# Transformer layer with differential attention, gated delta-rule branch and feed-forward network

A Trainium2 kernel in raw Bass, and a series of changes to it. Each change is traced through the code, then its result is given.

Weights stream through four `raw` slots. SyncE loads a chunk, ScalarE or GpSimd makes its high part `whi`, GpSimd subtracts to make `wlo`, and TensorE accumulates three products per slice in a PSUM bank. A prologue loads parameters, normalises `x_tok`, transposes it through the banks of `IN_BANKS`, and splits it into `hn_hi` and `hn_lo`. TensorE, ScalarE and VectorE then each run a `turn` per head, which interleaves the delta-rule scan of one head with the attention of the next and with projection gemms that fill TensorE's gaps; mixing, feed-forward and embedding parts follow. Counting semaphores order everything: `arrived`, `high_ready`, `low_ready`, `product_ready` and `bank_free` for the weight stream, and named ones for the other buffers. The helpers `done` and `link` also make the issuing engine wait for its own instruction.

## The inputs

The reference program's inputs, by name, type and shape:

~~~text
x: float32 [1, 512, 1024]
p: float32 [1, 1, 512, 256]
w_in: float32 [1, 1024, 9232]
attn_norm: float32 [1, 1024]
qnorm_a: float32 [1, 64]
knorm_a: float32 [1, 64]
lam_a: float32 [1, 4, 64]
subln_a: float32 [1, 128]
rel_bias: float32 [32, 8]
conv_b: float32 [1, 4, 3072]
a_log_b: float32 [1, 8]
dt_bias_b: float32 [1, 8]
onorm_b: float32 [1, 128]
w_br_a: float32 [1, 1024, 1024]
w_br_b: float32 [1, 1024, 1024]
w_out: float32 [1, 1024, 1024]
ffn_norm: float32 [1, 1024]
w_up: float32 [1, 1024, 5632]
conv_ff: float32 [1, 3, 5632]
conv_ff_bias: float32 [1, 5632]
w_down: float32 [1, 2816, 1024]
ple_norm: float32 [1, 1024]
w_ple_gate: float32 [1, 1024, 1024]
w_ple_proj: float32 [1, 256, 1024]
~~~

## The kernel

This version passes the check below. Parts that the changes do not touch are left out, as marked.

~~~python
import math
from contextlib import ExitStack
import numpy as np
import concourse.bass as bass
from concourse import mybir
F32 = mybir.dt.float32
F32R = mybir.dt.float32r
ALU = mybir.AluOpType
ACT = mybir.ActivationFunctionType
AX_X = mybir.AxisListType.X
P = 128
T = 512
NT = T // P
D = 1024
KD = D // P
H = 8
HEAD = 64
LEVELS = (1, 2, 4, 8, 16, 32, 64)
NL = len(LEVELS)
STEPS = ((3, 2, 1, 1, 2), (2,) * 6, (1, 1, 1, 1, 1, 1), (3, (1, 1), (1, 1), (1, 1), (1, 1)), (4, 8))
STEPS_LEAD = ((8, 1, 1, 1, 2), (1,) * 6, (1, 1, 1, 1, 1, 1), (2, (1, 1), (1, 1), (1, 1), (1, 1)), (4, 6))
STEPS_LATE = ((4, 2, 1, 1, 2), (2,) * 6, (0, 0, 0, 0, 0, 0), (2, (1, 0), (1, 0), (1, 0), (1, 0)), (0, 0))
STEPS_LAST = ((4, 4, 4, 2, 2), (3,) * 6, (3, 3, 3, 3, 3, 3), (3, (1, 1), (1, 1), (1, 1), (1, 1)), (0, 0))
FF = 2816
KF = FF // P
PLE = 256
KP = PLE // P
PIECE = 2
EPS = 1e-6
NEG = -1e30
LAM_INIT = 0.8 - 0.6 * math.exp(0.0)
COLS = {"qa": 0, "ka": D, "va": 2 * D, "qb": 3 * D, "kb": 4 * D, "vb": 5 * D, "zb": 6 * D,
        "ba": 7 * D, "g0": 7 * D + 16, "g1": 8 * D + 16}
C_ID, C_FLIP, C_CUM, C_HALF, C_ONES, C_MASK, C_LEVEL, C_HOT = 0, 1, 2, 3, 4, 5, 6, 13
CONST_COLS = C_HOT * P + 384
LINE = 384
PA_ATTN, PA_FFN, PA_PLE, PA_CONV, PA_QN, PA_KN, PA_SUB, PA_ON = 0, 8, 16, 24, 120, 121, 122, 123
PA_TAP = (128, 128 + 44, 256)
PA_FBIAS = 256 + 44
# ... lines 40 to 42 left out
    def put(n, a):
        c[:, n * P:(n + 1) * P] = a
# ... lines 45 to 77 left out
    def at(self, n, turn=0):
        turn, n = turn + n // len(self.slots), n % len(self.slots)
        s, b = self.slots[n], self.banks[n]
        return Chunk(turn * len(self.slots) + (self.first + n), s,
                     turn * self.slots.count(s) + (self.slot0.get(s, 0) + self.slots[:n].count(s) + 1),
                     b, turn * self.banks.count(b) + (self.bank0.get(b, 0) + self.banks[:n].count(b)))
TURN = ("qb", "kb", "vb", "zb", "qa", "ka", "va")
LEAD = ("qb", "kb", "vb", "qa", "ka", "va")
LATE = ("qb", "kb", "vb", "zb")
LAST = ("zb",)
HEAD_BANKS = (1, 0, 2)
AHEAD = {"qa": 2, "ka": 2, "va": 2, "qb": 1, "kb": 1, "vb": 1, "zb": 0}
# ... lines 90 to 93 left out
        def heads(n):
            k = self.count - 4
            return Segment(self, 1, [(self.count + i) % 4 for i in range(n)], [HEAD_BANKS[(k + i) % 3] for i in range(n)])
# ... lines 97 to 113 left out
FFN_PARTS = (8, 8, 6)
FFN_FIRST = (0, 8, 16)
FFN_ORDER = (("up", 0), ("up", 1), ("down", 0), ("up", 2), ("down", 1), ("down", 2))
FFN_HALF = (0, 1, 0)
def build(nc, x, p, w_in, attn_norm, qnorm_a, knorm_a, lam_a, subln_a, rel_bias, conv_b, a_log_b,
# ... lines 119 to 122 left out
    with ctx:
        def sb(name, shape, dt=F32, stack=ctx):
            return stack.enter_context(nc.sbuf_tensor(name, shape, dt))
        sems = {}
        def sem(name):
            if name not in sems:
                sems[name] = ctx.enter_context(nc.semaphore(name))
            return sems[name]
# ... lines 131 to 138 left out
        def const(n):
            return sq[:, n * P:(n + 1) * P]
# ... lines 141 to 209 left out
        bank = [ctx.enter_context(nc.psum_tensor(f"bank{b}", [P, T], F32)) for b in range(8)]
        def tiles(b):
            return bank[b][:, :].rearrange("p (t c) -> p t c", c=P)
        def lane(a, n, odd):
            return a.rearrange("p (b two m) -> p b two m", two=2, m=LEVELS[n])[:, :, odd, :]
# ... lines 215 to 218 left out
        dram_line = nc.dram_tensor("bias_line", (H, LINE), F32, kind="Internal").ap()
        w_in0, w_up0, w_down0, gate0, proj0 = w_in[0], w_up[0], w_down[0], w_ple_gate[0], w_ple_proj[0]
        bra0, brb0, wout0 = w_br_a[0], w_br_b[0], w_out[0]
        ss0, rs0, lam_s, nlam, gq8, gsub, alexp = (sm[:, 0:4], sm[:, 4:8], sm[:, 8:10], sm[:, 10:11],
                                                   sm[:, 11:12], sm[:, 12:13], sm[:, 16:24])
        lnx = sm[:, 24:28]
        (G_B, G_A, G_BETA, G_G, G_CUM, G_SUM, G_NEG, G_EXP, G_BEG, G_KD, G_T, G_U) = range(12)
        def gt(n):
            return gates[:, n, :, :]
        def gcols(n, h):
            return gates[:, n, :, bass.ds(h, 1)]
        def dyn(t, i):
            return t[:, bass.ds(i, 1), :].rearrange("p a t -> p (a t)")
        def col(n, i=None):
            return pt[:, n:n + 1] if i is None else pt[:, bass.ds(i + n, 1)]
        arrived = [sem(f"w_arrived{s}") for s in range(4)]
        high_ready, low_ready, product_ready = sem("w_high"), sem("w_low"), sem("product")
        bank_free = [sem(f"bank_read{b}") for b in range(4)]
        block = ctx.enter_context(nc.Block())
        IN_BANKS = (3, 4, 5, 1, 2, 7)
        @block.sync
        def _(sp):
            def load(c, w, col0, k=KD, row0=0):
                if not isinstance(c.number, int):
                    split = sp.to_reg(c.number - 3)
                    sp.wait_ge(sem("consts_in"), 16)
                    sp.wait_ge(low_ready, split)
                elif c.number > 3:
                    sp.wait_ge(low_ready, c.number - 3)
                src = w[row0:row0 + k * P, bass.ds(col0, P)].rearrange("(k p) n -> p k n", p=P)
                sp.dma_start(raw[c.slot][:, 0:k, :], src).then_inc(arrived[c.slot], 16)
            for t in range(NT):
                sp.dma_start(x_tok[:, t, :], x[0, t * P:(t + 1) * P, :]).then_inc(sem(f"x_in{t}"), 16)
                if t == 0:
                    sp.dma_start(sq[:, :], consts[:, 0:C_HOT * P]).then_inc(sem("consts_in"), 16)
            load(stream.ba.at(0), w_in0, COLS["ba"])
            sp.dma_start(hot[:, :], consts[0:33, C_HOT * P:]).then_inc(sem("small_in"), 16)
            sp.dma_start(tab[0:32, :], rel_bias).then_inc(sem("small_in"), 16)
            load(stream.first.at(0), w_in0, COLS["qa"])
            sp.dma_start(lamr[:, :, :], lam_a[0].partition_broadcast(P)).then_inc(sem("small_in"), 16)
            sp.dma_start(alog[:, :], a_log_b[0].partition_broadcast(P)).then_inc(sem("small_in"), 16)
            sp.dma_start(dtb[:, :], dt_bias_b[0].partition_broadcast(P)).then_inc(sem("small_in"), 16)
            for n, name in enumerate(("ka", "va")):
                load(stream.first.at(1 + n), w_in0, COLS[name])
# ... lines 263 to 267 left out
            for n, name in enumerate(LEAD):
                load(stream.lead.at(n), w_in0, COLS[name] + (AHEAD[name] - 1) * P)
            for h in range(H - 2):
                for n, name in enumerate(TURN):
# ... lines 272 to 314 left out
        def _(pool):
            def split(c, k=KD):
                pool.wait_ge(high_ready, c.number + 1)
                for k0 in range(0, k, PIECE):
                    ks = slice(k0, min(k0 + PIECE, k))
                    ins = pool.tensor_tensor(wlo[c.slot][:, ks, :], raw[c.slot][:, ks, :],
                                             whi[c.slot][:, ks, :].bitcast(F32), ALU.subtract)
                ins.then_inc(low_ready, 1)
            def both(c):
                if isinstance(c.number, int):
                    come, multiplied = c.arrival * 16, c.number - 3
                else:
                    come, multiplied = pool.to_reg(c.arrival * 16), pool.to_reg(c.number - 3)
                    pool.wait_ge(sem("consts_in"), 16)
                pool.wait_ge(arrived[c.slot], come)
                if not isinstance(multiplied, int) or multiplied > 0:
                    pool.wait_ge(product_ready, multiplied)
                pool.tensor_copy(whi[c.slot][:, :, :], raw[c.slot][:, :, :]).then_inc(high_ready, 1)
                split(c)
            for c in [stream.ba.at(0)] + [stream.first.at(n) for n in range(3)] + [stream.lead.at(n) for n in range(6)]:
                both(c)
            for h in range(H - 2):
                for n in range(7):
                    both(stream.heads[h].at(n))
            for n in range(4):
                both(stream.late.at(n))
            both(stream.last.at(0))
            for n in range(8 + 3):
                both(stream.mix_a.at(n))
            split(stream.mix_a.at(8 + 3))
            for n in range(12, 16):
                split(stream.mix_a.at(n))
            segments = [(stream.mix_b, [KD] * 4), (stream.out, [KD] * 4)]
            for name, part in FFN_ORDER:
                if name == "up":
                    segments.append((stream.up[part], [KD] * 4))
                else:
                    segments.append((stream.down[part], [FFN_PARTS[part]] * 4))
            segments.append((stream.ple, [KD, KP] * 2))
            for seg, ks in segments:
                with pool.Fori(0, seg.turns) as n:
                    for q in range(4):
                        split(seg.at(q, n), ks[q])
        @block.tensor
        def _(pe):
            for name in ("a_turned", "a_scores"):
                pe.sem_inc(sem(name), 1)
            def gemm(c, x_hi, x_lo, k=KD, x0=0, more=None, ready=None):
                pe.wait_ge(low_ready, c.number + 1)
                if not isinstance(c.uses, int) or c.uses > 0:
                    pe.wait_ge(bank_free[c.bank], c.uses)
                acc = bank[c.bank][:, :]
                for i in range(k):
                    if ready is not None:
                        pe.wait_ge(sem(ready[0]), ready[1] + i + 1)
                    for n, (w, xx) in enumerate(((whi, x_hi), (whi, x_lo), (wlo, x_hi))):
                        last = i == k - 1 and n == 2
                        mm = pe.matmul(acc, w[c.slot][:, i, :], xx[:, x0 + i, :],
                                       start=(i == 0 and n == 0), stop=last)
                    if i < k - 1:
                        yield
                if more is not None:
                    mm = more(acc)
                mm.then_inc(product_ready, 1)
# ... lines 379 to 384 left out
                def __init__(self, *gens):
                    self.gens = list(gens)
                def step(self, n=1):
                    for _ in range(n):
                        while self.gens:
                            try:
                                next(self.gens[0])
                                break
                            except StopIteration:
                                self.gens.pop(0)
                def rest(self):
                    while self.gens:
                        self.step()
            pe.wait_ge(sem("consts_in"), 16)
            pe.wait_ge(sem("params_in"), 16 * 13)
            pe.wait_ge(sem("small_in"), 16 * 5)
            pe.wait_ge(sem("tab_set"), 1)
            pe.transpose(bank[7][:, 0:124], prow[0:124, 0, :], ident[0:124, 0:124])
            pe.transpose(bank[7][:, P:P + 88], prow[0:88, 1, :], ident[0:88, 0:88])
            pe.transpose(bank[7][:, 2 * P:2 * P + 88], prow[0:88, 2, :], ident[0:88, 0:88]).then_inc(sem("params_T"), 1)
            pe.matmul(bank[6][0:H, 0:LINE], tab[:, :], hot[:, :], start=True, stop=True).then_inc(sem("line_mm"), 1)
            pe.wait_ge(sem("pt_ready"), 1)
            for t in range(NT):
                pe.wait_ge(sem("x_normed"), t + 1)
                for c in range(len(IN_BANKS)):
                    mm = pe.transpose(bank[IN_BANKS[c]][:, t * P:(t + 1) * P], x_tok[:, t, c * P:(c + 1) * P], ident)
                    if t == NT - 1:
                        mm.then_inc(sem("x_T"), 1)
            for c in range(len(IN_BANKS), KD):
                pe.wait_ge(sem("h_split"), c - len(IN_BANKS) + 1)
                for t in range(NT):
                    mm = pe.transpose(bank[IN_BANKS[c % len(IN_BANKS)]][:, t * P:(t + 1) * P], x_tok[:, t, c * P:(c + 1) * P], ident)
                mm.then_inc(sem("x_T"), 1)
            run(gemm(stream.ba.at(0), hn_hi, hn_lo, ready=("h_split", 0)))
            run(gemm(stream.first.at(0), hn_hi, hn_lo), gemm(stream.first.at(1), hn_hi, hn_lo))
            pe.wait_ge(sem("ba_copied"), 1)
# ... lines 421 to 435 left out
            def qk_sum(h, n, c):
                pe.wait_ge(sem("a_sq"), h * 2 + (n + 1))
                pe.matmul(bank[c.bank][:, :], half, sqr[n][:, :], start=True, stop=True).then_inc(sem("a_sum"), 1)
# ... lines 439 to 462 left out
            def attend(h):
                pe.wait_ge(sem("a_wT"), h * 4 + 4)
                pe.wait_ge(sem("va_ready"), h + 1)
                for t in range(NT):
                    mm = pe.matmul(bank[3][:, t * P:T], va[:, t * P:(t + 1) * P], wT[:, t, t * P:T],
                                   start=(t == 0), stop=(t == NT - 1), skip_group_check=True)
                mm.then_inc(sem("a_out"), 1)
            def b_sum(h, n):
# ... lines 471 to 473 left out
                else:
                    pe.wait_ge(sem("b_ln"), h * 2 + 1)
                pe.matmul(bank[6][:, :], ones, sqb[n][:, :], start=True, stop=True).then_inc(sem("b_sum"), 1)
            def rows(h, plane, done):
                for t in range(NT):
                    mm = pe.transpose(tiles(6)[:, t, :], gates[:, plane, t, h:h + 1].to_broadcast([P, P]), ident)
                mm.then_inc(sem(done), 1)
            def ob_sum(h):
                pe.wait_ge(sem("ob_sq"), h + 1)
                pe.matmul(bank[5][:, :], ones, sqo[:, :], start=True, stop=True).then_inc(sem("ob_sum"), 1)
            def turn(h, at, fill, delta=True, attention=True, more_a=True, steps=STEPS):
# ... lines 485 to 524 left out
                for n in range(1, NL):
# ... lines 526 to 544 left out
                    if n == 1 and delta:
# ... lines 546 to 549 left out
                        mm.then_inc(sem("vb_T"), 1)
                    if n in (2, 4) and attention:
                        turn_w(a, n // 2)
                        f.step(1)
                        scores(a, n // 2 + 1)
                    if n == 3 and attention:
                        if delta:
                            pe.wait_ge(sem("turned_read"), h + 1)
                        rows(a, G_CUM, "g_rows")
                    if n == 4 and attention:
                        pe.wait_ge(sem("g_rows_read"), a + 1)
                        pe.wait_ge(sem("eg"), a + 1)
                        rows(a, G_BETA, "b_rows")
                    if n in (5, 6) and attention:
                        b_sum(a, n - 5)
                if delta:
# ... lines 566 to 578 left out
                for t in range(NT):
                    ts = slice(t * P, (t + 1) * P)
                    if delta and t > 0:
                        pe.wait_ge(sem("state"), h * 3 + t)
                        pe.matmul(tiles(7)[:, t, :], wt_[:, t, :], state[:, :], start=False, stop=True,
                                  skip_group_check=True).then_inc(sem("ws"), 1)
                        pe.matmul(bank[6][:, ts], state[:, :], qeg[:, t, :], start=True, stop=False, skip_group_check=True)
                    f.step(scan[1 + t][0])
                    if delta:
                        pe.wait_ge(sem("vnew"), h * NT + (t + 1))
                        if t == 0:
                            pe.wait_ge(sem("w_copied"), h + 1)
                        if t < NT - 1:
                            pe.matmul(bank[5][:, 0:P], kdec[:, t, :], us[:, t, :], start=True, stop=True).then_inc(sem("kv"), 1)
                        if t == 0 and attention:
                            pe.wait_ge(sem("b_ln"), a * 2 + 2)
                        mm = pe.matmul(bank[6][:, ts], us[:, t, :], at_[:, t, :], start=(t == 0), stop=True, skip_group_check=True)
                        if t == NT - 1:
                            mm.then_inc(sem("ob_mm"), 1)
                    f.step(scan[1 + t][1])
                    if t == 0 and attention:
                        attend(a)
                    if t == 2 and attention:
                        pe.wait_ge(sem("oa_sq"), a + 1)
                        pe.matmul(bank[4][:, :], ones, pr[1][:, :], start=True, stop=True).then_inc(sem("oa_sum"), 1)
                for n, name in enumerate(("qa", "ka")):
                    f.step(late[n])
                    if more_a:
                        qk_sum(h + 2, n, at(name))
                f.rest()
            def fill_of(seg, names, h=0):
                return [gemm(seg.at(n, h), hn_hi, hn_lo) for n in range(len(names))]
            def place(seg, names, h=0):
                return lambda name: seg.at(names.index(name), h)
            turn(-1, place(stream.lead, LEAD), fill_of(stream.lead, LEAD), delta=False, steps=STEPS_LEAD)
            for h in range(H - 2):
                turn(h, place(stream.heads[h], TURN), fill_of(stream.heads[h], TURN))
            turn(H - 2, place(stream.late, LATE), fill_of(stream.late, LATE), more_a=False, steps=STEPS_LATE)
            pe.wait_ge(sem("oa_done"), H + 1)
            fill = [gemm(stream.last.at(0), hn_hi, hn_lo)]
            for n in range(2):
                fill += [gemm(stream.mix_a.at(q, n), hn_hi, hn_lo) for q in range(2)]
                fill += [gemm(stream.mix_a.at(2 + q, n), oa_hi, oa_lo, ready=("o_split", 0) if n + q == 0 else None)
                         for q in range(2)]
            turn(H - 1, None, fill, attention=False, more_a=False, steps=STEPS_LAST)
            ob_sum(H - 1)
            def mix(seg, n, hi, lo, ready=None):
# ... lines 626 to 682 left out
            def ple(n, q):
                run(gemm(stream.ple.at(2 * q, n), hn_hi, hn_lo))
                run(gemm(stream.ple.at(2 * q + 1, n), p_hi, p_lo, KP))
# ... lines 686 to 694 left out
        def _(act):
            act.sem_inc(sem("a_exp"), 1)
            def done(ins, name, value):
                ins.then_inc(sem(name) if isinstance(name, str) else name, 1)
                act.wait_ge(sem(name) if isinstance(name, str) else name, value)
            def rsqrt(dst, src, scale, names, value):
                done(nc.scalar.activation(dst, src, ACT.Ln, bias=sm[:, 28:29], scale=scale), names[0], value)
                done(nc.scalar.activation(dst, dst, ACT.Exp, scale=-0.5), names[1], value)
            def high(c):
                act.wait_ge(arrived[c.slot], c.arrival * 16)
                if not isinstance(c.number, int) or c.number > 3:
                    act.wait_ge(product_ready, c.number - 3)
                done(nc.scalar.activation(whi[c.slot][:, :, :], raw[c.slot][:, :, :], ACT.Copy), high_ready, c.number + 1)
            act.preload_act_table_set("natural_log_exp_and_others")
            rows = [
                (0, PA_ATTN, attn_norm[0].rearrange("(r c) -> r c", c=P)),
                (0, PA_FFN, ffn_norm[0].rearrange("(r c) -> r c", c=P)),
                (0, PA_PLE, ple_norm[0].rearrange("(r c) -> r c", c=P)),
                (0, PA_CONV, conv_b[0].rearrange("j (r c) -> (j r) c", c=P)),
                (0, PA_SUB, subln_a),
                (0, PA_ON, onorm_b),
                (1, 0, conv_ff[0, 0:2].rearrange("j (r c) -> (j r) c", c=P)),
                (2, 0, conv_ff[0, 2:3].rearrange("j (r c) -> (j r) c", c=P)),
                (2, 2 * KF, conv_ff_bias[0].rearrange("(r c) -> r c", c=P)),
            ]
            for plane, row, src in rows:
                act.dma_start(prow[row:row + src.shape[0], plane, :], src).then_inc(sem("params_in"), 16)
            for half_ in range(2):
                for row, src in ((PA_QN, qnorm_a), (PA_KN, knorm_a)):
                    act.dma_start(prow[row:row + 1, 0, half_ * 64:half_ * 64 + 64], src).then_inc(sem("params_in"), 16)
            act.wait_ge(sem("eps_set"), 1)
            for t in range(NT):
                act.wait_ge(sem(f"x_in{t}"), 16)
                done(nc.scalar.activation(junk[:, :], x_tok[:, t, :], ACT.Square, accum_out=ss0[:, t:t + 1]),
                     "x_sq", t + 1)
                done(nc.scalar.activation(lnx[:, t:t + 1], ss0[:, t:t + 1], ACT.Ln, bias=sm[:, 28:29], scale=1.0 / D),
                     "x_ln", t + 1)
                done(nc.scalar.activation(rs0[:, t:t + 1], lnx[:, t:t + 1], ACT.Exp, scale=-0.5), "x_r", t + 1)
            act.wait_ge(sem("pt_ready"), 1)
            for c in range(KD):
                act.wait_ge(sem("x_T"), c + 1)
                done(nc.scalar.activation(hn_hi[:, c, :], bank[IN_BANKS[c % len(IN_BANKS)]][:, :], ACT.Copy,
                                          scale=pt[:, PA_ATTN + c:PA_ATTN + c + 1]), "h_high", c + 1)
            def prep_qk(h, n, c):
                dst = (qa_raw, ka_raw)[n]
                act.wait_ge(product_ready, c.number + 1)
                act.wait_ge(sem("qka_ready"), h * 2 + 1)
                done(nc.scalar.activation(dst[:, :], bank[c.bank][:, :], ACT.Copy), "qka_raw", h * 2 + (n + 1))
                done(nc.scalar.activation(sqr[n][:, :], dst[:, :], ACT.Square), "a_sq", h * 2 + (n + 1))
            def prep_r(h, n, c):
                act.wait_ge(sem("a_sum"), h * 2 + (n + 1))
                done(nc.scalar.activation(sqr[n][:, :], bank[c.bank][:, :], ACT.Ln, bias=sm[:, 28:29], scale=1.0 / 64),
                     bank_free[c.bank], c.uses + 1)
                done(nc.scalar.activation(sqr[n][:, :], sqr[n][:, :], ACT.Exp, scale=-0.5), "a_r", h * 2 + (n + 1))
            def prep_v(h, c):
                act.wait_ge(product_ready, c.number + 1)
                done(nc.scalar.activation(va_raw[:, :], bank[c.bank][:, :], ACT.Copy), bank_free[c.bank], c.uses + 1)
                act.sem_inc(sem("va_raw"), 1)
            def v_copy(h):
                act.wait_ge(sem("va_T"), h + 1)
                done(nc.scalar.activation(va[:, :], bank[4][:, :], ACT.Copy), "va_ready", h + 1)
            act.wait_ge(sem("lam_sum"), 1)
            done(nc.scalar.activation(lam_s, lam_s, ACT.Exp), "lam_exp", 1)
            done(nc.scalar.activation(alexp, alog[:, :], ACT.Exp), "a_exp0", 1)
            prep_qk(0, 0, stream.first.at(0))
            def plane(n):
                return gates[:, n, :, :].rearrange("p t h -> p (t h)")
            act.wait_ge(sem("ba_planes"), 2)
            done(nc.scalar.activation(plane(G_BETA), plane(G_B), ACT.Exp, scale=-1.0), "beta_exp", 1)
            done(nc.scalar.activation(plane(G_T), plane(G_A), ACT.Abs), "soft", 1)
            done(nc.scalar.activation(plane(G_U), plane(G_T), ACT.Exp, scale=-1.0), "soft", 2)
            done(nc.scalar.activation(plane(G_T), plane(G_U), ACT.Ln, bias=sm[:, 29:30]), "soft", 3)
            prep_qk(0, 1, stream.first.at(1))
            prep_v(0, stream.first.at(2))
            act.wait_ge(sem("g_cum"), 1)
            done(nc.scalar.activation(plane(G_EXP), plane(G_CUM), ACT.Exp), "g_exp", 1)
            act.wait_ge(sem("g_rest"), 1)
            done(nc.scalar.activation(plane(G_KD), plane(G_T), ACT.Exp), "g_kd", 1)
            prep_r(0, 0, stream.first.at(0))
            prep_r(0, 1, stream.first.at(1))
            def softmax(h, i):
                w = (i + 1) * P
                act.wait_ge(sem("a_nmax"), h * 4 + (i + 1))
                act.wait_ge(sem("a_turned"), h * 4 + i + 1)
                for j in range(2):
                    done(nc.scalar.activation(pr[j][:, 0:w], bank[3 + j][:, 0:w], ACT.Exp,
                                              bias=ast[:, 2 + j:3 + j], scale=-1.0, accum_out=ast[:, 4 + j:5 + j]),
                         "a_exp", h * 8 + (2 * i + j + 1) + 1)
            def keep_w(h, i):
# ... lines 784 to 786 left out
            taken = [0]
            def link(ins):
                taken[0] += 1
                done(ins, "scalar_step", taken[0])
            def sigmoid(s, made, value):
                link(nc.scalar.activation(s, s, ACT.Ln, bias=sm[:, 29:30]))
                done(nc.scalar.activation(s, s, ACT.Exp, scale=-1.0), made, value)
            def first_tap(h, n, c):
                act.wait_ge(product_ready, c.number + 1)
# ... lines 796 to 801 left out
                done(nc.scalar.activation((qb, kb, vb)[n][:, :], bank[c.bank][:, :], ACT.Copy,
                                          scale=col(PA_CONV + 72 + 8 * n, h)), f"tap{n}", h + 1)
            def silu_exp(h, n):
                s = silu[n % 2][:, :]
                act.wait_ge(sem(f"b_conv{n}"), h + 1)
                if n == 0 and h > 0:
                    act.wait_ge(sem("vb_ready"), h)
                if n == 1 and h > 1:
                    act.wait_ge(sem("zb_ready"), h - 1)
                if n == 2:
                    act.wait_ge(sem("b_silu"), h * 2 + 1)
                link(nc.scalar.activation(s, (qb, kb, vb)[n][:, :], ACT.Exp, scale=-1.0))
                sigmoid(s, f"b_sigmoid{n}", h + 1)
            def gate_z(h, c, attention):
# ... lines 816 to 826 left out
            def square_b(h, n):
                act.wait_ge(sem("b_silu"), h * 2 + (n + 1))
                done(nc.scalar.activation(sqb[n][:, :], (qb, kb)[n][:, :], ACT.Square), "b_sq", h * 2 + (n + 1))
            def ob_r(h):
                act.wait_ge(sem("ob_sum"), h + 1)
                rsqrt(sqo[:, :], bank[5][:, :], 1.0 / P, ("ob_sum_read", "ob_r"), h + 1)
            def turn(h, at, delta=True, attention=True, more_a=True):
                a = h + 1
                if not attention:
# ... lines 836 to 922 left out
            def place(seg, names, h=0):
                return lambda name: seg.at(names.index(name), h)
# ... lines 925 to 999 left out
        def _(dve):
# ... lines 1001 to 1005 left out
            def done(ins, name, value):
                ins.then_inc(sem(name) if isinstance(name, str) else name, 1)
                dve.wait_ge(sem(name) if isinstance(name, str) else name, value)
            def link(ins):
                links[2] += 1
                ins.then_inc(sem("vector_step"), 1)
                dve.wait_ge(sem("vector_step"), links[0] + links[2])
            def section():
                links[0], links[2] = links[0] + links[2], 0
# ... lines 1015 to 1023 left out
            V = nc.vector
            done(V.memset(sm[:, 28:29], EPS), "eps_set0", 1)
            done(V.memset(sm[:, 29:30], 1.0), "eps_set", 1)
            done(V.memset(tab[32:33, :], NEG), "tab_set", 1)
            dve.wait_ge(sem("params_T"), 1)
            link(V.tensor_copy(pt[:, 0:124], bank[7][:, 0:124]))
            link(V.tensor_copy(pt[:, P:P + 88], bank[7][:, P:P + 88]))
            done(V.tensor_copy(pt[:, 2 * P:2 * P + 88], bank[7][:, 2 * P:2 * P + 88]), "pt_ready", 1)
            dve.wait_ge(sem("line_mm"), 1)
            done(V.tensor_copy(line[:, :], bank[6][0:H, 0:LINE]), "line_ready", 1)
            for t in range(NT):
                dve.wait_ge(sem("x_r"), t + 1)
                done(V.tensor_scalar(x_tok[:, t, :], x_tok[:, t, :], rs0[:, t:t + 1], None, ALU.mult), "x_normed", t + 1)
            for c in range(KD):
                dve.wait_ge(sem("h_high"), c + 1)
                done(V.scalar_tensor_tensor(out=hn_lo[:, c, :], in0=bank[IN_BANKS[c % len(IN_BANKS)]][:, :],
                                            scalar=pt[:, PA_ATTN + c:PA_ATTN + c + 1],
                                            in1=hn_hi[:, c, :].bitcast(F32), op0=ALU.mult, op1=ALU.subtract),
                     "h_split", c + 1)
            dve.wait_ge(sem("small_in"), 16 * 5)
            link(V.tensor_tensor(lamp[:, :, :], lamr[:, 0:4:2, :], lamr[:, 1:4:2, :], ALU.mult))
            done(V.tensor_reduce(lam_s, lamp[:, :, :], AX_X, ALU.add), "lam_sum", 1)
            dve.wait_ge(sem("lam_exp"), 1)
            link(V.tensor_scalar(nlam, lam_s[:, 1:2], lam_s[:, 0:1], -LAM_INIT, ALU.subtract, ALU.add))
            link(V.tensor_scalar(gq8, pt[:, PA_QN:PA_QN + 1], -(64 ** -0.5), None, ALU.mult))
            link(V.tensor_scalar(gsub, pt[:, PA_SUB:PA_SUB + 1], 1.0 - LAM_INIT, None, ALU.mult))
            c = stream.ba.at(0)
            dve.wait_ge(product_ready, c.number + 1)
            link(V.tensor_copy(ba_sb[:, :], bank[c.bank][0:16, :]))
            done(V.tensor_copy(ba_sb[:, 0:1], ba_sb[:, 0:1]), "ba_copied", 1)
            dve.sem_inc(bank_free[c.bank], 1)
            dve.wait_ge(sem("ba_T"), 1)
            turned = bank[5][:, 0:64].rearrange("p (t c) -> p t c", c=16)
            done(V.tensor_copy(gt(G_B), turned[:, :, 0:H]), "ba_planes", 1)
            dve.wait_ge(sem("a_exp0"), 1)
            done(V.tensor_tensor(gt(G_A), turned[:, :, H:2 * H],
                                 dtb[:, :].unsqueeze(1).to_broadcast([P, NT, H]), ALU.add), "ba_planes", 2)
            for n in range(H // 2):
                dve.wait_ge(sem("bias_mm"), n + 1)
                done(V.tensor_copy(bias[:, 2 * n:2 * n + 2, :].rearrange("p a b -> p (a b)"), bank[6 + n % 2][:, :]),
                     "bias_ready", n + 1)
            dve.wait_ge(sem("soft"), 3)
            link(V.tensor_scalar(gt(G_BETA), gt(G_BETA), 1.0, None, ALU.add))
            link(V.reciprocal(gt(G_BETA), gt(G_BETA)))
            link(V.scalar_tensor_tensor(out=gt(G_U), in0=gt(G_A), scalar=0.0, in1=gt(G_T), op0=ALU.max, op1=ALU.add))
            done(V.scalar_tensor_tensor(out=gt(G_G), in0=gt(G_U), scalar=-1.0,
                                        in1=alexp.unsqueeze(1).to_broadcast([P, NT, H]), op0=ALU.mult, op1=ALU.mult),
                 "g_ready", 1)
            dve.wait_ge(sem("g_sums"), 1)
# ... lines 1073 to 1075 left out
            dve.wait_ge(sem("g_kd"), 1)
            link(V.tensor_tensor(gt(G_BEG), gt(G_BETA), gt(G_EXP), ALU.mult))
            def prep(h, n):
                dve.wait_ge(sem("a_r"), h * 2 + (n + 1))
                dve.wait_ge(sem("a_scores"), h * 4 + 1)
                done(V.scalar_tensor_tensor(out=(qa, ka)[n][:, :], in0=(qa_raw, ka_raw)[n][:, :],
                                            scalar=(gq8, pt[:, PA_KN:PA_KN + 1])[n], in1=sqr[n][:, :],
                                            op0=ALU.mult, op1=ALU.mult), "qka_ready", h * 2 + (n + 1) + 1)
            def maxima(h, i):
                w, near = (i + 1) * P, min(i + 1, 2) * P
                dve.wait_ge(sem("a_scores"), h * 4 + (i + 1) + 1)
                for j in range(2):
                    b = bank[3 + j]
                    ins = V.tensor_tensor(b[:, w - near:w], b[:, w - near:w], bias_of(h, near), ALU.subtract)
                link(ins)
                dve.wait_ge(sem("a_exp"), h * 8 + 2 * i + 1)
                for j in range(2):
                    ins = V.tensor_reduce(ast[:, 2 + j:3 + j], bank[3 + j][:, 0:w], AX_X, ALU.min)
                done(ins, "a_nmax", h * 4 + (i + 1))
            def bias_of(h, near):
                return bias[:, bass.ds(h, 1), 256 - near:256].rearrange("p a b -> p (a b)")
            def combine(h, i):
                w = (i + 1) * P
                dve.wait_ge(sem("a_exp"), h * 8 + (2 * i + 2) + 1)
                link(V.reciprocal(ast[:, 6:8], ast[:, 4:6]))
                link(V.tensor_scalar(pr[1][:, 0:w], pr[1][:, 0:w], ast[:, 7:8], nlam, ALU.mult, ALU.mult))
                done(V.scalar_tensor_tensor(out=pr[0][:, 0:w], in0=pr[0][:, 0:w], scalar=ast[:, 6:7],
                                            in1=pr[1][:, 0:w], op0=ALU.mult, op1=ALU.add), "a_w", h * 4 + (i + 1))
            def conv(h, n, c):
                y, src = (qb, kb, vb)[n], bank[c.bank]
                def tap(j):
                    return col(PA_CONV + 24 * j + 8 * n, h)
                def middle(j):
                    back = 3 - j
                    if j == 2:
                        dve.wait_ge(sem(f"tap{n}"), h + 1)
                    link(V.scalar_tensor_tensor(out=y[:, back:], in0=src[:, 0:T - back], scalar=tap(j),
                                                in1=y[:, back:], op0=ALU.mult, op1=ALU.add))
                def end():
                    done(V.scalar_tensor_tensor(out=y[:, 3:], in0=src[:, 0:T - 3], scalar=tap(0),
                                                in1=y[:, 3:], op0=ALU.mult, op1=ALU.add), bank_free[c.bank], c.uses + 1)
                    dve.sem_inc(sem(f"b_conv{n}"), 1)
                return [lambda: middle(2), lambda: middle(1), end]
            def finish_silu(h, n):
                y = (qb, kb, vb)[n]
                def end():
                    dve.wait_ge(sem(f"b_sigmoid{n}"), h + 1)
                    done(V.tensor_tensor(y[:, :], y[:, :], silu[n % 2][:, :], ALU.mult), *(
                        ("b_silu", h * 2 + (n + 1)) if n < 2 else ("vb_ready", h + 1)))
                return [end]
            def steps(*lists):
                for some in lists:
                    for step in some:
                        step()
            def flat(t):
                return t[:, :, :].rearrange("p t c -> p (t c)")
            def level_mask(n):
                return const(C_LEVEL + n).unsqueeze(1).to_broadcast([P, NT, P])
            def make_ct(h, n):
                done(V.tensor_tensor(ct[n % 2][:, :, :], lt[:, :, :], level_mask(n), ALU.mult), "ct", h * NL + (n + 1))
            def scale_qk(h, n):
                dve.wait_ge(sem("b_r"), h * 2 + (n + 1))
                y = (qb, kb)[n]
                done(V.scalar_tensor_tensor(out=y[:, :], in0=y[:, :], scalar=(P ** -0.5, 1.0)[n], in1=sqb[n][:, :],
                                            op0=ALU.mult, op1=ALU.mult), "qkb_ready", h * 2 + (n + 1))
# ... lines 1141 to 1147 left out
            def decay_beta(h):
                dve.wait_ge(sem("dec"), h + 1)
                dve.wait_ge(sem("b_rows"), h + 1)
                done(V.tensor_tensor(flat(decb), flat(dec), bank[6][:, :], ALU.mult), "decb", h + 1)
# ... lines 1152 to 1154 left out
            def turn(h, at, delta=True, attention=True, more_a=True):
# ... lines 1156 to 1167 left out
                if delta:
# ... lines 1169 to 1177 left out
                    done(V.tensor_tensor(kdec[:, :, :], tiles(6), gcols(G_KD, h).to_broadcast([P, NT, P]), ALU.mult),
                         "kb_read", h + 1)
                if not attention:
                    low_a(range(4))
                if attention:
                    maxima(a, 1)
                for n in range(1, NL):
# ... lines 1185 to 1197 left out
                    if n == 2:
# ... lines 1199 to 1204 left out
                        if attention:
                            maxima(a, 2)
                            steps(finish_silu(a, 0))
                    if n == 3 and attention:
                        decay(a)
                        combine(a, 2)
                    if n == 4 and attention:
                        steps(conv(a, 1, at("kb")))
                        maxima(a, 3)
                        decay_beta(a)
                    if n == 5 and attention:
                        steps(finish_silu(a, 1))
                        combine(a, 3)
                    if n == 6 and attention:
                        scale_qk(a, 0)
                    if not attention:
                        if n in (1, 2):
                            low_a(range(2 * n + 2, 2 * n + 4))
                        if n in (4, 5):
                            mix_a(n - 4, stream.mix_a.at(2 + n - 4), sqr[n - 4])
                side = []
                if attention:
                    side = conv(a, 2, at("vb")) + [lambda: scale_qk(a, 1)]
                if attention:
                    side = side + finish_silu(a, 2)
                if delta and (more_a or not attention):
                    side = side + [lambda: finish_z(h)]
                if delta:
                    dve.wait_ge(sem("u_mm"), h + 1)
                    done(V.tensor_copy(us[:, 0, :], tiles(7)[:, 0, :]), "vnew", h * NT + 1)
                for t in range(NT):
                    if delta and t > 0:
                        dve.wait_ge(sem("ws"), h * 3 + t)
                        done(V.tensor_copy(us[:, t, :], tiles(7)[:, t, :]), "vnew", h * NT + t + 1)
                    if side:
                        side.pop(0)()
                    if delta and t < NT - 1:
                        dve.wait_ge(sem("kv"), h * 3 + (t + 1))
                        if t == 0:
                            done(V.tensor_copy(state[:, :], bank[5][:, 0:P]), "state", h * 3 + 1)
                        else:
                            done(V.scalar_tensor_tensor(out=state[:, :], in0=state[:, :], scalar=egl[:, h % 2, t, :],
                                                        in1=bank[5][:, 0:P], op0=ALU.mult, op1=ALU.add),
                                 "state", h * 3 + (t + 1))
                    if side:
                        side.pop(0)()
                steps(side)
                if attention:
                    dve.wait_ge(sem("oa_r"), a + 1)
                    done(V.scalar_tensor_tensor(out=dyn(o_a, a),
                                                in0=bank[3][:, :], scalar=gsub, in1=pr[1][:, :],
                                                op0=ALU.mult, op1=ALU.mult), "oa_done", a + 2)
                    if not more_a:
                        finish_z(h)
                if more_a:
                    prep(h + 2, 0)
                if delta:
                    dve.wait_ge(sem("ob_sq"), h + 1)
                    done(V.scalar_tensor_tensor(out=dyn(o_b, h), in0=bank[6][:, :], scalar=col(PA_ON), in1=zb[:, :],
                                                op0=ALU.mult, op1=ALU.mult), "ob_scaled", h + 1)
                if more_a:
                    prep(h + 2, 1)
            def finish_z(h):
                dve.wait_ge(sem("z_sigmoid"), h + 1)
                done(V.tensor_tensor(zb[:, :], zb[:, :], silu[1][:, :], ALU.mult), "zb_ready", h + 1)
# ... lines 1270 to 1279 left out
            def place(seg, names, h=0):
                return lambda name: seg.at(names.index(name), h)
            prep(0, 0)
            prep(0, 1)
            LINKS = {}
# ... lines 1285 to 1328 left out
                            def tap(j):
                                return col(PA_TAP[j] + q * KF, f)
# ... lines 1331 to 1399 left out
            def ple_turn(n):
                gated(n, 1)
                gated(n, 2)
# ... lines 1403 to 1408 left out
_INS = ["x", "p", "w_in", "attn_norm", "qnorm_a", "knorm_a", "lam_a", "subln_a", "rel_bias", "conv_b",
        "a_log_b", "dt_bias_b", "onorm_b", "w_br_a", "w_br_b", "w_out", "ffn_norm", "w_up", "conv_ff",
        "conv_ff_bias", "w_down", "ple_norm", "w_ple_gate", "w_ple_proj"]
def kernel(**inputs):
# ... lines 1413 to 1417 left out
    args = [nc.dram_tensor(n, a.shape, mybir.dt.from_np(a.dtype), kind="ExternalInput").ap()
            for n, a in arrays.items()]
    args.append(nc.dram_tensor("out_0", (1, T, D), F32, kind="ExternalOutput").ap())
# ... lines 1421 to 1424 left out
~~~

## The check

Each version is built for the chip and then run in the instruction-level simulator with its race detector on. The run must end, and the outputs must be finite and agree with the reference within bounds. A version can fail by a data race (a PSUM bank conflict among them), a semaphore race, a deadlock, NaN or inf, wrong values, a read of memory that it has not written, or a refusal by the build. The simulator fills memory that was never written with NaN and refuses most reads of bytes that still belong to an earlier tile.

## Change 1, to the kernel above

~~~diff
--- before.py
+++ after.py
@@ -235,7 +235,7 @@
         high_ready, low_ready, product_ready = sem("w_high"), sem("w_low"), sem("product")
         bank_free = [sem(f"bank_read{b}") for b in range(4)]
         block = ctx.enter_context(nc.Block())
-        IN_BANKS = (3, 4, 5, 1, 2, 7)
+        IN_BANKS = (3, 4, 5, 1, 2, 0)
         @block.sync
         def _(sp):
             def load(c, w, col0, k=KD, row0=0):
@@ -403,7 +403,6 @@
             pe.transpose(bank[7][:, P:P + 88], prow[0:88, 1, :], ident[0:88, 0:88])
             pe.transpose(bank[7][:, 2 * P:2 * P + 88], prow[0:88, 2, :], ident[0:88, 0:88]).then_inc(sem("params_T"), 1)
             pe.matmul(bank[6][0:H, 0:LINE], tab[:, :], hot[:, :], start=True, stop=True).then_inc(sem("line_mm"), 1)
-            pe.wait_ge(sem("pt_ready"), 1)
             for t in range(NT):
                 pe.wait_ge(sem("x_normed"), t + 1)
                 for c in range(len(IN_BANKS)):
~~~

The sixth entry of `IN_BANKS` becomes bank 0 instead of bank 7, and TensorE no longer waits for `pt_ready` before it transposes `x_tok`. Two things are to be checked: whether the parameter transposes in `bank[7]` are copied to `pt` before TensorE next writes that bank, and whether `hn_hi` and `hn_lo` have both read the sixth chunk from `bank[0]` before any `gemm` writes there.

The three parameter transposes write `bank[7]`, and VectorE copies them to `pt`, the last copy under `"pt_ready"`. `done` makes VectorE wait for that copy, and its first `"x_normed"` increment comes later in its program. TensorE waits for `x_normed` at 1 before it transposes `x_tok`, so `pt` is filled before those transposes write any bank; TensorE's one write in between, the `line_mm` matmul, goes to `bank[6]`.

`bank_free` covers banks 0 to 3, so a gemm accumulates in one of those. Banks 1, 2 and 3 hold chunks 3, 4 and 6 when the `stream.ba.at(0)` gemm starts; it works in the kernel only in bank 0, which `IN_BANKS` left free. Chunk 5 now lies in `bank[0]`.

Both reads of chunk 5 are finished only at `h_split` 6. Before the gemm TensorE has waited for `h_split` 2, and slice `i` waits for `i + 1`, so slices 0 to 4 write `bank[0]` without needing that 6. ScalarE's read for `hn_hi[:, 5, :]` waits only for `x_T` 6, raised before the gemm. Nothing orders the two: TensorE may write and ScalarE read one bank at the same time.

Verdict: it fails with a data race.

Result: the version failed with a data race.

~~~text
PsumBankConflict: PSUM bank conflict (core 0): Activation READ(bank0) and the earlier PE WRITE(bank0) both use PSUM bank 0, partitions 0-31, and nothing orders them: the earlier instruction is PE instruction #43 and engine Activation is only synchronized with PE instructions through #28. Two engines may not access one 2048-byte PSUM bank within the same 32-partition quadrant at the same time, reads included and whether or not their bytes overlap (here partitions 0-127 on PE and 0-127 on Activation): the bank is one single-ported RAM per partition and the hardware does not arbitrate. On trn2 the NEFF runs to completion and NRT reports TRAINIUM_NC_ERROR_TYPE_PSUM_COLLISION (NRT_EXEC_COMPLETED_WITH_ERR, code 1004), a colliding read can return corrupted data and a colliding Activation or DVE write is mostly dropped; measured for every pairing of a PE write, an Activation read or write and a DVE read or write in one block, clean across quadrants and across banks. Order the two with a semaphore wait, or put them on different banks. (neuron-cc's scheduler fences such pairs, in a pass concourse does not run; Tile serializes the accesses to each PSUM bank.)
[cut]
~~~

## Change 2, to the kernel above

~~~diff
--- before.py
+++ after.py
@@ -1040,9 +1040,6 @@
                                             scalar=pt[:, PA_ATTN + c:PA_ATTN + c + 1],
                                             in1=hn_hi[:, c, :].bitcast(F32), op0=ALU.mult, op1=ALU.subtract),
                      "h_split", c + 1)
-            dve.wait_ge(sem("small_in"), 16 * 5)
-            link(V.tensor_tensor(lamp[:, :, :], lamr[:, 0:4:2, :], lamr[:, 1:4:2, :], ALU.mult))
-            done(V.tensor_reduce(lam_s, lamp[:, :, :], AX_X, ALU.add), "lam_sum", 1)
             dve.wait_ge(sem("lam_exp"), 1)
             link(V.tensor_scalar(nlam, lam_s[:, 1:2], lam_s[:, 0:1], -LAM_INIT, ALU.subtract, ALU.add))
             link(V.tensor_scalar(gq8, pt[:, PA_QN:PA_QN + 1], -(64 ** -0.5), None, ALU.mult))
@@ -1211,8 +1208,8 @@
                     if n == 4 and attention:
                         steps(conv(a, 1, at("kb")))
                         maxima(a, 3)
+                    if n == 5 and attention:
                         decay_beta(a)
-                    if n == 5 and attention:
                         steps(finish_silu(a, 1))
                         combine(a, 3)
                     if n == 6 and attention:
@@ -1225,10 +1222,10 @@
                 side = []
                 if attention:
                     side = conv(a, 2, at("vb")) + [lambda: scale_qk(a, 1)]
+                if delta and (more_a or not attention):
+                    side = side + [lambda: finish_z(h)]
                 if attention:
                     side = side + finish_silu(a, 2)
-                if delta and (more_a or not attention):
-                    side = side + [lambda: finish_z(h)]
                 if delta:
                     dve.wait_ge(sem("u_mm"), h + 1)
                     done(V.tensor_copy(us[:, 0, :], tiles(7)[:, 0, :]), "vnew", h * NT + 1)
~~~

VectorE drops the `lamp` product and the reduction into `lam_s`, runs `decay_beta` at `n == 5`, and puts `finish_z` ahead of `finish_silu(a, 2)` in `side`. Two things are to be checked: whether `lam_s` is filled and `lam_sum` raised before ScalarE's Exp that raises `lam_exp`, and whether `decay_beta` reads the beta rows in `bank[6]` before `b_sum(a, 0)` overwrites them.

After the `hn_lo` loop VectorE's next instruction is now `dve.wait_ge(sem("lam_exp"), 1)`. ScalarE raises `lam_exp` with the Exp on `lam_s`, which stands behind `act.wait_ge(sem("lam_sum"), 1)`. The one increment that met this wait was the `done(..., "lam_sum", 1)` of the removed reduction on VectorE. `lam_sum` stays 0, ScalarE stops, `lam_exp` stays 0, and VectorE stops. The removed lines also filled `lam_s`, but the Exp that would read it never starts.

`decay_beta` waits for `b_rows` and reads `bank[6]`, while `b_sum(a, 0)` writes that bank at `n == 5`. Both belong to `turn`, which on VectorE lies behind the stopped prologue, so the moved read and the reordered `side` are never met.

The stop spreads. VectorE never reaches the copy into `ba_sb`, its `"ba_copied"` increment, or `dve.sem_inc(bank_free[c.bank], 1)`. The bank of the `ba` gemm therefore keeps a `bank_free` count of 0, and a gemm reusing it with `c.uses` of 1 waits forever; `pe.wait_ge(sem("ba_copied"), 1)` stands behind as well. TensorE, ScalarE and VectorE are all parked.

Verdict: it deadlocks.

Result: the version deadlocked.

~~~text
DeadlockException: Deadlock detected!
simulate(): machine quiescent with 50 timeline(s) still parked — deadlock:
  core 0 I-1652: parked on DeviceAcquire { device: Engine { engine: PE, component: WAIT_STAGE }, role: OTHER, parts: DeviceParts { mask: 65535, mode: 0 } }
  core 0 I-1652: parked on SemWait { wait: SyncWait { sync_type: semaphore, id: 107, ant_name: Some("bank_read0"), wait_mode: sem_ge_imm, wait_value: Some(1), wait_reg: None }, receive_overhead_ns: 29 }
  core 0 I-1653: parked on DeviceAcquire { device: Engine { engine: PE, component: WAIT_STAGE }, role: OTHER, parts: DeviceParts { mask: 65535, mode: 0 } }
  core 0 I-1654: parked on DeviceAcquire { device: Engine { engine: PE, component: WAIT_STAGE }, role: OTHER, parts: DeviceParts { mask: 65535, mode: 0 } }
[cut]
~~~

## Change 3, to the kernel above

~~~diff
--- before.py
+++ after.py
@@ -403,7 +403,6 @@
             pe.transpose(bank[7][:, P:P + 88], prow[0:88, 1, :], ident[0:88, 0:88])
             pe.transpose(bank[7][:, 2 * P:2 * P + 88], prow[0:88, 2, :], ident[0:88, 0:88]).then_inc(sem("params_T"), 1)
             pe.matmul(bank[6][0:H, 0:LINE], tab[:, :], hot[:, :], start=True, stop=True).then_inc(sem("line_mm"), 1)
-            pe.wait_ge(sem("pt_ready"), 1)
             for t in range(NT):
                 pe.wait_ge(sem("x_normed"), t + 1)
                 for c in range(len(IN_BANKS)):
~~~

TensorE no longer waits for `pt_ready` between the parameter transposes and the transposes of `x_tok`. Two things are to be checked: whether `x_normed` reaching 1 implies that VectorE has finished copying `bank[7]` to `pt`, and whether every later TensorE write of `bank[6]` is ordered after the copy into `line` without that wait.

VectorE waits for `params_T`, then copies the three column ranges of `bank[7]` into `pt`: two under `link`, the last under `done` with `"pt_ready"`. Each helper makes VectorE wait for the instruction's own increment before going on. The loop that raises `"x_normed"` stands after these copies. `x_normed` at 1 therefore means that all three reads of `bank[7]` are complete, and TensorE's `pe.wait_ge(sem("x_normed"), t + 1)` with `t` of 0 precedes the first transpose into `IN_BANKS`, whose sixth entry is that bank. ScalarE, which takes `pt` as a scale, keeps its own `pt_ready` wait.

The copy `V.tensor_copy(line[:, :], bank[6][0:H, 0:LINE])` stands between the `pt` copies and the same loop, and `done` waits for `line_ready` 1. It too is complete when `x_normed` reaches 1. After the `line_mm` matmul TensorE's next instruction is that `x_normed` wait, so every later write of `bank[6]` follows it in program order, and the Trainium skill's PSUM page states that matmuls start and complete in that order. The removed wait was implied by the one that remains.

Verdict: it passes the check.

Result: the version passed the check.

## Change 4, to the kernel above

~~~diff
--- before.py
+++ after.py
@@ -753,10 +753,10 @@
             def v_copy(h):
                 act.wait_ge(sem("va_T"), h + 1)
                 done(nc.scalar.activation(va[:, :], bank[4][:, :], ACT.Copy), "va_ready", h + 1)
-            act.wait_ge(sem("lam_sum"), 1)
-            done(nc.scalar.activation(lam_s, lam_s, ACT.Exp), "lam_exp", 1)
-            done(nc.scalar.activation(alexp, alog[:, :], ACT.Exp), "a_exp0", 1)
+            for c in (stream.first.at(0), stream.first.at(1), stream.first.at(2)):
+                high(c)
             prep_qk(0, 0, stream.first.at(0))
+            high(stream.lead.at(0))
             def plane(n):
                 return gates[:, n, :, :].rearrange("p t h -> p (t h)")
             act.wait_ge(sem("ba_planes"), 2)
@@ -765,7 +765,9 @@
             done(nc.scalar.activation(plane(G_U), plane(G_T), ACT.Exp, scale=-1.0), "soft", 2)
             done(nc.scalar.activation(plane(G_T), plane(G_U), ACT.Ln, bias=sm[:, 29:30]), "soft", 3)
             prep_qk(0, 1, stream.first.at(1))
+            high(stream.lead.at(1))
             prep_v(0, stream.first.at(2))
+            high(stream.lead.at(2))
             act.wait_ge(sem("g_cum"), 1)
             done(nc.scalar.activation(plane(G_EXP), plane(G_CUM), ACT.Exp), "g_exp", 1)
             act.wait_ge(sem("g_rest"), 1)
~~~

ScalarE drops the `lam_sum` wait and the Exp activations on `lam_s` and `alog`, and gains `high` calls for three chunks of `stream.first` and three of `stream.lead`. Two things are to be checked: whether each of these chunks has its `whi` written and `high_ready` raised exactly once across ScalarE and GpSimd, and whether `lam_exp` and `a_exp0` reach the values VectorE waits for.

GpSimd runs `both` on `ba`, three `first` and six `lead` chunks, numbers 0 to 9. `both` copies `raw` to `whi`, raises `high_ready`, and `split` raises `low_ready`. ScalarE's `high` now also reads `raw`, writes `whi` and raises `high_ready` for numbers 1 to 6, so these six are made twice.

SyncE's `load` refills a slot once `low_ready` reaches `c.number - 3`. `stream.lead.at(1)`, number 5, waits for 2, which GpSimd reaches after splitting `stream.first.at(0)`, number 1, the earlier tenant of `raw[1]`. GpSimd gets there by its own copy, without ScalarE. ScalarE's `high(stream.first.at(0))` comes after the whole `hn_hi` loop and waits only for `arrived[1]` at 16, the first load. Its read of `raw[1]` and the second load, which takes `arrived[1]` to 32, are unordered.

`lam_exp` and `a_exp0` lose the activations that raised them, so VectorE also stops at `dve.wait_ge(sem("lam_exp"), 1)`. That stall shows only once every engine is idle; ScalarE executes the unordered read before then, directly after its `hn_hi` loop.

Verdict: it fails with a data race.

Result: the version failed with a data race.

~~~text
RaceCondition: Single-core race (core 0)
READ(w_raw1) without proper synchronization with prior op WRITE(w_raw1) that updates w_arrived1 to 32, but this READ only waited on w_arrived1 >= 16. The prior op is SDMA packets on HWDGE queue of SP (qSPDynamicHW) engines 0,1,2,3,4,5,6,7,8,9,10,11,12,13,14,15 (#17 on engine 0).
Prior Instruction I-73 :  SP DMACopy wait:S[w_low]>=2 out=[dt.float32@w_raw1_set:[[1024, 128], [128, 8], [1, 128]]] in=[dt.float32@in_w_in_set+4096:[[9232, 128], [1181696, 8], [1, 128]]] queue=qSPDynamicHW mode=Copy oob_is_err=True cce_op=AluOpType.bypass single_packet=False ant_dge_precooked=True  update:S[w_arrived1]+=16
[cut]
~~~
